# A change to a kernel

A Trainium2 kernel in Tile. Each change is traced through the code before it is run; then its result is given, and at the end why.

## The inputs

From the reference program:

~~~python
D_MODEL = 1024
BATCH = 1
SEQ = 2048
DEPTH = 1
D_INNER = D_MODEL
HEAD_DIM = 64
N_HEADS = D_INNER // HEAD_DIM
N_MIXERS = 2
GRID_W = 64
NA_ROWS = 8
NA_COLS = 16
NA_QBLOCK = 16
NA_KBLOCK = NA_QBLOCK + NA_COLS
DIL_PAIRS = ((128, 1), (512, 4), (2048, 16))
N_DIL_GROUPS = len(DIL_PAIRS)
RMS_EPS = 1e-6
NEG_INF = -1e30
kernel_name = "hybrid_natten_dilated_encoder"
_drawn_inputs = setup_inputs
def setup_inputs(seed: int = 0) -> dict:
    key = jax.random.key(seed)
    ks = jax.random.split(key, 10)
    f32 = jnp.float32
    n_in_a = 4 * D_INNER
    n_in_b = (3 * N_DIL_GROUPS + 1) * D_INNER
    return {
        "x": jax.random.normal(ks[0], (BATCH, SEQ, D_MODEL), f32),
        "norm_0": 1.0 + 0.02 * jax.random.normal(ks[1], (D_MODEL,), f32),
        "w_in_0": jax.random.normal(ks[2], (D_MODEL, n_in_a), f32) * D_MODEL ** -0.5,
        "rpb_0": 0.02 * jax.random.normal(ks[3], (N_HEADS, 2 * NA_ROWS - 1, 2 * NA_COLS - 1), f32),
        "w_out_0": jax.random.normal(ks[4], (D_INNER, D_MODEL), f32) * D_INNER ** -0.5,
        "norm_1": 1.0 + 0.02 * jax.random.normal(ks[5], (D_MODEL,), f32),
        "w_in_1": jax.random.normal(ks[6], (D_MODEL, n_in_b), f32) * D_MODEL ** -0.5,
        "w_out_1": jax.random.normal(ks[7], (D_INNER, D_MODEL), f32) * D_INNER ** -0.5,
        "norm_f": 1.0 + 0.02 * jax.random.normal(ks[8], (D_MODEL,), f32),
    }
def setup_inputs(seed=0):
    import zlib
    import numpy as np
    out = dict(_drawn_inputs(seed))
    spreads = {}
    factors = {'norm_0': 8.0, 'rpb_0': 24.106, 'norm_f': 8.985}
    for name, (base, spread) in spreads.items():
        noise = np.random.default_rng([zlib.crc32(name.encode()), seed]).standard_normal(out[name].shape)
        drawn = base * np.exp(spread * noise) if base else spread * noise
        out[name] = __import__('jax').numpy.asarray(drawn.astype(out[name].dtype))
    for name, factor in factors.items():
        out[name] = (out[name] * factor).astype(out[name].dtype)
    return out
~~~

## The kernel

This version passes the check below. Parts that the changes do not touch are left out, as marked.

~~~python
from contextlib import ExitStack
import numpy as np
import concourse.bass as bass
import concourse.tile as tile
from concourse import mybir
from concourse._compat import with_exitstack
from concourse.masks import make_identity
F32 = mybir.dt.float32
F32R = mybir.dt.float32r
BF16 = mybir.dt.bfloat16
I32 = mybir.dt.int32
AF = mybir.ActivationFunctionType
# ... lines 13 to 15 left out
S, D, H, HD = 2048, 1024, 16, 64
# ... lines 17 to 27 left out
PLAIN = 6
# ... lines 29 to 35 left out
MASK_ALL = sum(sum(n) for n in MASK_N[:2])
LAST_ALL = sum(MASK_N[2])
KINDS = {"q": 0, "k": 4, "v": 8, "g": 12}
def mask_table():
    out = []
    for t, (u0, u1) in enumerate(TYPE_ROWS):
        T = (0, 1, 3)[t]
        for c, (v0, v1) in enumerate(TYPE_COLS):
            C = (0, 1, 3)[c]
# ... lines 45 to 59 left out
def build(ctx, tc, x, xr, xt, wg, rpb, last, w_out, n0, nf, masks, out):
# ... lines 61 to 76 left out
    qp = pool("qp", 2)
    vp = pool("vp", 2)
    vhalf = []
    def vh(shape, dt, nm):
# ... lines 81 to 84 left out
    sp = pool("sp", 2)
    xp = pool("xp", 8)
    mkp = pool("mkp", 1)
    pt = pool("pt", 1)
    mp = pool("mp", 10)
    ep = pool("ep", 2)
# ... lines 91 to 93 left out
    lp = pool("lp", 1)
# ... lines 95 to 103 left out
    for _ in range(8):
# ... lines 105 to 115 left out
    def rsqrt(y, m, n):
# ... lines 117 to 120 left out
        for _ in range(3):
# ... lines 122 to 132 left out
    def load_item(it):
# ... lines 134 to 138 left out
        elif kind == "w":
# ... lines 140 to 142 left out
    def use_item(it):
# ... lines 144 to 149 left out
        elif kind == "w":
# ... lines 151 to 252 left out
    def consume(n, asked=False, turn=False):
        for _ in range(n):
# ... lines 255 to 284 left out
    def must(*keys):
        assert all(k in written for k in keys), keys
        for n in range(len(later) - 1, -1, -1):
            if later[n][1] in keys:
                for _ in range(n + 1):
# ... lines 290 to 295 left out
    def give(kind, hp, c, t, bank_=False):
# ... lines 297 to 300 left out
        to, at = (lambda o: lay(kind, o), of(kind, t)) if bank_ else (lambda o: o, t)
        if kind == "g":
            sg = ev([128, 512], F32, "sg")
            nc.scalar.activation(to(sg), at, AF.Tanh, scale=0.5)
            nc.vector.scalar_tensor_tensor(to(sg), to(sg), 1.0, at, op0=OP.add, op1=OP.mult)
            store(("g", hp, c), 12, lambda: nc.sync.dma_start(sgd[hp][:, s], sg))
            return
        if bank_:
            t = ev([128, 512], F32, kind)
            nc.scalar.activation(to(t), at, AF.Copy, scale=HD ** -0.5 if kind == "q" else 1.0)
        elif kind == "q":
# ... lines 312 to 337 left out
    order7 = (1, 6, 2, 7, 5, 4, 3)
    uses = {1: ("A11", "B11"), 2: ("A12", "B21"), 3: ("S4", "B22"), 4: ("A22", "T4"),
            5: ("S1", "T1"), 6: ("S2", "T2"), 7: ("S3", "T3")}
    quarter = {"A11": 0, "A12": 1, "A21": 2, "A22": 3}
    def seven_products(us, c0, X1, also):
        seq = [(n, P) for n in range(len(us)) for P in order7]
        last = len(us) - 1
        A, F, B, U = {}, {}, {}, {}
        made = [0]
        def load_w(n, f):
            A[n, f] = raw([128, 512], F32, "raw")
            k, j = us[n]
            b = 512 * quarter[f]
            nc.sync.dma_start(A[n, f], wg[KINDS[k] + j, :, b:b + 512])
        def form(n, P):
            src = A[n, uses[P][0]]
# ... lines 354 to 356 left out
        def sum_(n, f):
            a, b, o = {"S1": ("A21", "A22", OP.add), "S2": ("S1", "A11", OP.subtract),
                       "S3": ("A11", "A21", OP.subtract), "S4": ("A12", "S2", OP.subtract)}[f]
            A[n, f] = xp([128, 512], F32, "s") if f in ("S1", "S2") else A[n, {"S3": "A21", "S4": "A12"}[f]]
            nc.vector.tensor_tensor(A[n, f], A[n, a], A[n, b], o)
# ... lines 362 to 374 left out
        def keep(n):
            kind = us[n][0]
            U[n, 1] = ep([128, 512], F32, "p1")
            nc.scalar.activation(lay(kind, U[n, 1]), of(kind, B[n, 1]), AF.Copy)
        def add(n, i, P):
            kind = us[n][0]
            U[n, i] = xp([128, 512], F32, "u")
            nc.vector.tensor_tensor(lay(kind, U[n, i]), of(kind, B[n, P]), lay(kind, U[n, 1]), OP.add)
# ... lines 383 to 389 left out
        def ahead(i, lead=6):
            n, j = divmod(i, 7)
            if j == 5 and n + 2 <= last:
                for f in ("A21", "A22", "A11"):
                    load_w(n + 2, f)
            if j == 0 and n + 1 <= last:
                load_w(n + 1, "A12")
            while made[0] < len(seq) and made[0] <= i + lead:
                form(*seq[made[0]])
                made[0] += 1
            f = {0: "S1", 1: "S2", 2: "S3", 4: "S4"}.get(j)
            if f and n + 1 <= last:
                sum_(n + 1, f)
        def run():
            then = []
            for i, (n, P) in enumerate(seq):
# ... lines 406 to 410 left out
                elif P == 6:
                    add(n, "2", 6)
                elif P == 2:
# ... lines 414 to 417 left out
                elif P == 7:
                    add(n, "3", 7)
                elif P == 5:
                    out_(n, 1, c0 + 1, 5, U[n, "3"], then)
                elif P == 4:
                    out_(n, 1, c0, 4, U[n, 1], then)
                elif P == 3:
                    out_(n, 0, c0 + 1, 3, U[n, "2"], then)
# ... lines 426 to 454 left out
    def split_v(u, a, b, ks=(0, 1), by=None, fresh=True):
        t = VR[u, a, b].rearrange("p (k c) -> p k c", c=256)
        if ks[0] == 0 and (a == 0 if by is None else a == 1) and fresh:
# ... lines 458 to 486 left out
    def stage_one():
        us = [("k", j) for j in range(4)] + [(k, j) for j in range(4) for k in "qg"]
        X1 = {f: [(xs([128, 512], F32R, "h"), xs([128, 512], F32R, "l")) for _ in range(4)]
              for f in ("B12", "B11", "B21", "B22")}
        spot = mkp([128, 3, 512], F32, "spot")
        land = {f: [p([128, n], F32, "land")[:, :512] for _ in range(4)]
                for f, p, n in (("x22", xp, 512), ("x11", vh, 512))}
        land["x12"] = [kp([128, 960], F32, "land")[:, :512] for _ in range(2)] + [xp([128, 512], F32, "land") for _ in range(2)]
        sixth = sixths()
        land["x21"] = [spot[:, k] for k in range(3)] + [lp([128, 512], F32, "land")]
        slots = [(mp, 512)] * 8 + [(sp, 512)] * 2 + sixth[:2] + [(vh, 512)] * 4
        slots += sixth[2:] + [(mp, 512)] * 2 + [(qp, 512)] * 2
        def load(f, k):
            load_x(0, f, k, land[f][k])
        def split(f, t, k, scale=None):
            if f == "T1":
                X1.setdefault(f, []).append((xs([128, 512], F32R, "h"), xs([128, 512], F32R, "l")))
            elif f[0] == "T":
# ... lines 505 to 507 left out
        def load_rows(*hs):
            for t, j in hs:
                rows_in[t, j] = mp([128, 512], F32, "row")
# ... lines 511 to 514 left out
        def also(n, i):
# ... lines 516 to 519 left out
            if m < 8 and i == 2:
                more_rows[m] = xp([128, 512], F32, "row"), xp([128, 512], F32, "row")
# ... lines 522 to 532 left out
            if (n, i) == (-3, 5):
                spot2 = mkp([128, 3, 512], F32, "spot")
                L2["x11"] = [spot2[:, k] for k in range(3)] + [lp([128, 512], F32, "land")]
                for k in range(4):
                    load_x(2, "x11", k, L2["x11"][k])
            if (n, i) == (-2, 2):
                L2["x21"] = [xp([128, 512], F32, "land") for _ in range(4)]
# ... lines 540 to 546 left out
            if n == 0:
                if i == 0:
                    for a, b in ((0, 0), (1, 0), (0, 1)):
                        load_v0(0, a, b)
                    X2["B11"] = [(xs([128, 512], F32R, "h"), xs([128, 512], F32R, "l")) for _ in range(4)]
                    for k in (0, 1):
                        split_to(*X2["B11"][k], L2["x11"][k], None)
                elif i == 1:
                    for a, b in ((1, 1), (0, 2), (1, 2)):
                        load_v0(0, a, b)
                    for k in (2, 3):
                        split_to(*X2["B11"][k], L2["x11"][k], None)
                    split_v(0, 0, 0)
                    split_v(0, 1, 0)
                elif i == 2:
                    X2["B21"] = [(xs([128, 512], F32R, "h"), xs([128, 512], F32R, "l")) for _ in range(4)]
                    split_v(0, 0, 1)
                elif i == 3:
                    split_v(0, 1, 1)
                    L2["x12"] = [vh([128, 512], F32, "land") for _ in range(4)]
# ... lines 567 to 570 left out
                elif i in (4, 5):
                    for k in (0, 1) if i == 4 else (2, 3):
                        split_to(*X2["B21"][k], L2["x21"][k], None)
# ... lines 574 to 581 left out
        load_x(0, "x11", 0, land["x11"][0], parts_[0])
        nc.scalar.activation(onesr, ones, AF.Copy)
        load_v0(0, 1, 0, cols=parts_[0])
        load_x(0, "x11", 0, land["x11"][0], parts_[1])
# ... lines 586 to 588 left out
        for b in (1, 2, 3):
            for j in range(2):
                for a in range(2):
                    if b == 1:
                        load_v0(0, a, b, cols=parts_[j])
                    elif j == 0:
# ... lines 595 to 602 left out
        for k in range(NK):
            if k == 0:
                for h in range(2):
                    if h == 0:
                        split_v(0, 1, 0, (0,), nc.vector)
                    split_to(*(t[:, parts_[h]] for t in X1["B11"][0]), land["x11"][0][:, parts_[h]], gain("x11", 0))
                    if h == 0:
                        split_v(0, 0, 0, (0,), fresh=False)
                    values_of(X1, 0, (2 * h, 2 * h + 1), (0,))
                continue
            elif k == 1:
                split_v(0, 0, 0, (1,))
                split_v(0, 1, 0, (1,))
            elif k in (2, 3):
                split_v(0, 0, 1, (k - 2,))
                split_v(0, 1, 1, (k - 2,))
            elif k % 2 == 0:
# ... lines 620 to 622 left out
            split("B" + f[1:], land[f][k % 4], k % 4, f)
            values_of(X1, 0, (0, 1, 2, 3), (k,))
        for k in range(4):
            split("B12", land["x12"][k], k, "x12")
# ... lines 627 to 631 left out
        for k in range(4):
            split("B22", land["x22"][k], k, "x22")
# ... lines 634 to 655 left out
        for k in range(4):
            y = ev([128, 512], F32, "y")
            a, b, c = land["x11"][k], land["x12"][k], land["x22"][k]
# ... lines 659 to 668 left out
        def t4():
            for k in range(4):
                d = land["x21"][k]
                nc.vector.scalar_tensor_tensor(d, d, gain("x21", k), land["x11"][k], op0=OP.mult, op1=OP.subtract)
        def some(f, x, *ks):
            return lambda: [split(f, land[x][k], k) for k in ks]
        def slot(*is_):
            return lambda: [ahead(i, -1) for i in is_]
        def t1(*ks):
            return lambda: [split("T1", land["x12"][k], k, "x11") for k in ks]
        v = lambda t: lambda: evac_v(1, t, ps[t])
        tile_v(4, some("T2", "x11", 0, 1, 2, 3))
        tile_v(5, v(4), t4, slot(-9), some("T3", "x22", 0, 1))
        tile_v(6, v(5), some("T3", "x22", 2, 3), slot(-8, -7))
# ... lines 683 to 698 left out
    def stage_two():
        x12, x11, x21 = L2["x12"], L2["x11"], L2["x21"]
        x22 = [xp([128, 512], F32, "land") for _ in range(4)]
        sixth = sixths()
        for k in range(4):
            load_x(2, "x22", k, x22[k])
        slots = {"T2": [(mp, 512)] * 8,
                 "T3": [(sp, 512)] * 2 + sixth[:5] + [(lp, 512)],
                 "T4": [(vh, 512)] * 4 + [(mp, 512)] * 2 + [sixth[5], (qp, 512)]}
        def also(n, i):
            if n == 0:
                if i == 0:
                    load_ahead()
                    load_e(0, 0, xp)[0]()
                elif i == 1:
                    load_e(0, 0, xp)[1]()
                    load_masks()
                elif i == 2:
                    for f in load_e(order[1][0], 0, homes=accs):
# ... lines 718 to 735 left out
        def block(f, x, *ks):
            def g():
                if f not in X2:
                    X2[f] = [(xs([128, 512], F32R, "h"), xs([128, 512], F32R, "l")) for _ in range(4)]
# ... lines 740 to 769 left out
        def t1(*ks):
            def g():
                for k in ks:
                    split_to(*X2["B12"][k], x12[k], None)
                X2["T1"] = X2["B12"]
            return g
        pair(0, (8, 9), both(w(0, 3), lambda: spread_rstd(3)), both(lw(1, 0), block("B12", x12, 0, 1)), block("B12", x12, 2, 3),
             block("B22", x22, 0, 1))
        pair(0, (10, 11), both(v(0, 8, 9), block("B22", x22, 2, 3)), t123(0), t123(1), lw(1, 1))
# ... lines 779 to 782 left out
        pair(1, (14,), both(v(1, 13), form("T3", x22, 0)), form("T3", x22, 1))
        pair(1, (15,), both(v(1, 14), lambda: ahead(-9, -1)), form("T3", x22, 2), form("T3", x22, 3))
# ... lines 785 to 789 left out
        for k in range(4):
            hh[k, 2], hl[k, 2] = X2["B11"][k]
            hh[k, 3], hl[k, 3] = X2["B12"][k]
            hh[4 + k, 2], hl[4 + k, 2] = X2["B21"][k]
            hh[4 + k, 3], hl[4 + k, 3] = X2["B22"][k]
# ... lines 795 to 814 left out
    KT, VT, QT, EM, SG, E = {}, {}, {}, {}, {}, {}
# ... lines 816 to 833 left out
    def load_q(p, T):
        must(("q", p, T))
        def queries():
            QT[p, T] = qp([128, 512], F32, "q")
# ... lines 838 to 845 left out
    def load_sg(p, T):
        must(("g", p, T))
        SG[p, T] = sp([128, 512], F32, "sgt")
        nc.sync.dma_start(SG[p, T], sgd[p][:, T * 512:T * 512 + 512])
    def load_e(p, ty, pool_=None, homes=None):
        r0, r1 = (4, 15) if ty == 0 else (0, 15)
        def rows(s):
            t = (homes[s] if homes else (pool_ or ep)([128, 512], F32, "e"))[:, :480]
            E[p, s] = t.rearrange("p (u v) -> p u v", v=32)
            nc.sync.dma_start(t[:, r0 * 32:r1 * 32], rpb[2 * p + s][:, r0 * 32:r1 * 32])
        return [lambda: rows(0), lambda: rows(1)]
    def bias(p, ty, cty):
# ... lines 858 to 861 left out
        for s in range(2):
            t = mp([128, 512], F32, "em")[:, :n]
            EM[p, ty, cty, s] = t
            (nc.gpsimd if attending[0] or not s else nc.vector).tensor_tensor(
                sh(t), E[p, s][:, u0 + 4:u1 + 4, v0 + 8:v1 + 8].rearrange("p u (s v) -> p s u v", v=8), sh(MK[0][:, m0:m0 + n]), OP.add)
    def load_last(p):
        if p % 2:
            ts = [mp([128, 512], F32, "em") for _ in range(6)]
        else:
            m = mkp([128, 1536], F32, "em")
            e = [ep([128, 512], F32, "em") for _ in range(2)]
            ts = [m[:, :288], m[:, 288:576], m[:, 576:960], m[:, 960:1344], e[0], e[1]]
        fs = []
        at = 0
        for cty, n in enumerate(MASK_N[2]):
            for s in range(2):
                EM[p, 2, cty, s] = t = ts.pop(0)[:, :n]
                fs.append(lambda t=t, a=at, n=n, s=s: nc.sync.dma_start(t, last[2 * p + s, :, a:a + n]))
            at += n
        return fs
    X, PT, O, ST = {}, {}, {}, {}
    def scores(i, between=None):
# ... lines 884 to 896 left out
        for j, (C, pst) in enumerate(got):
            n = (r1 - r0) * width(C)
            X[i, C] = [xp([128, 512], F32, f"x{s}")[:, :n] for s in range(2)]
# ... lines 900 to 923 left out
    def places(m):
        p, T = order[m]
        put, at = {}, [1024, 1024]
        for C in range(4):
# ... lines 928 to 932 left out
            for blk in part:
                for s in range(2):
                    h = blk[2] // 64
                    put[C, blk[0], s, h] = at[h]
                    at[h] += 64
        return put
    def turns(m):
# ... lines 940 to 949 left out
        for b in range(2):
# ... lines 951 to 965 left out
            for n in range(max(len(l) for l in lists)):
                for h in range(2):
                    if n < len(lists[h]):
                        o, C, s, at = lists[h][n]
                        q = slice(64 * h, 64 * h + 64)
                        nc.tensor.transpose(banks_[o // 512, h][:k, o % 512:o % 512 + 64], X[2 * m + b, C][s][q, at:at + k], ident[q, q])
# ... lines 972 to 974 left out
    def values(i):
# ... lines 976 to 983 left out
        for C in cs:
            X.pop((i, C))
            full, part = split(C)
            for b, (strip, _, q0, nq) in enumerate(full + part):
                for s in range(2):
                    h = slice(q0 // 64, (q0 + nq) // 64)
                    at = put[C, strip, s, h.start]
                    to = o[s * 64:s * 64 + 64, C * 128 + q0:C * 128 + q0 + nq]
                    nc.tensor.matmul(to.rearrange("d (h q) -> d h q", q=64) if nq > 64 else to,
                                     vt[:k, strip, s * 64:s * 64 + 64], t[:k, h, at:at + 64] if nq > 64 else t[:k, h.start, at:at + 64],
                                     start=b == 0, stop=b == len(full + part) - 1, skip_group_check=True)
        if cs[1] == 3:
            del VT[p, T]
            og = ev([128, 512], F32, "og")
            nc.vector.tensor_tensor(og, o, SG.pop((p, T)), OP.mult)
            def keep():
                nc.sync.dma_start(ogd[T][:, :, slot(T, p)], og.rearrange("p (i q) -> p i q", i=4))
                written.add(("og", p, T))
                stored_at[p, T] = clock[0]
            store(("og", p, T), 4, keep)
    late = {}
    def late_loads():
        for j in range(2):
            nc.sync.dma_start(accs[j], bass.AP(tensor=nf.tensor, offset=nf.offset + 512 * j,
                                               ap=[[0, 128], [1, 512]]))
            store(("nf", j), 36, lambda j=j: nc.scalar.activation(accs[j], accs[j], AF.Copy, scale=float(D) ** 0.5 * NF_SCALE))
        late["nf"] = accs
    RES, G, Y = {}, {}, {}
    tiles = S // 128
    def og_ready(n):
        T = n // 4
        return all(("og", p, T) in written and clock[0] - stored_at[p, T] >= 12 for p in range(NP))
    def load_og(n):
        T, i = divmod(n, 4)
        must(*[("og", p, T) for p in range(NP)])
        G[n] = t = wp([128, NK, 128], F32, "ograw")
        nc.sync.dma_start(t, ogd[T][:, i])
    def load_res(n, j):
        RES[n, j] = rbp([128, 512], F32, "xr")
        nc.sync.dma_start(RES[n, j], x[n * 128:n * 128 + 128, 512 * j:512 * j + 512])
    def split_og(n):
        t = G[n]
        state["event"] = clock[0]
        h, l = wp([128, NK, 128], F32R, "gh"), wp([128, NK, 128], F32R, "gl")
        for j in range(2):
            s = slice(4 * j, 4 * j + 4)
            nc.scalar.activation(h[:, s], t[:, s], AF.Copy)
            nc.vector.tensor_tensor(l[:, s], t[:, s], h[:, s].bitcast(F32), OP.subtract)
        G[n] = [(h[:, i], l[:, i]) for i in range(NK)]
    squared = [0]
    def add_rows(n, j, ps):
        xr = RES.pop((n, j))
        state["event"] = clock[0]
        if n not in Y:
            Y[n] = [None, None], tiny.tile([128, 8], F32, name="st3")
        y, st = (raw if j and n < 3 else ev)([128, 512], F32, "y"), Y[n][1]
        Y[n][0][j] = y
        if n == tiles - 1:
            cut = [slice(0, 256), slice(256, 512)] if j else [slice(0, 512)]
            for s in cut:
                nc.vector.tensor_tensor(y[:, s], ps[:, s], xr[:, s], OP.add)
            for k, s in enumerate(cut):
                to = st[:, (j if k == 0 else 5):(j if k == 0 else 5) + 1]
                nc.scalar.activation(xr[:, s], y[:, s], AF.Square, scale=0.5 ** 0.5, accum_out=to)
            if j == 0:
                nc.vector.tensor_scalar(st[:, 6:7], st[:, 0:1], 0.5 * D * EPS, None, op0=OP.add)
                nc.scalar.activation(st[:, 7:8], st[:, 6:7], AF.Sqrt)
            else:
                nc.vector.tensor_scalar(st[:, 7:8], st[:, 1:2], st[:, 6:7], None, op0=OP.add)
            w = ev([128, 512], F32, "yw")
            nc.vector.scalar_tensor_tensor(w, y, 0.5 ** 0.5 / NF_SCALE, late["nf"][j], op0=OP.mult, op1=OP.mult)
            Y[n][0][j] = w
            squared[0] += 1
            return
        nc.vector.tensor_tensor(y, ps, xr, OP.add)
        def square():
            nc.scalar.activation(xr, y, AF.Square, scale=0.5 ** 0.5, accum_out=st[:, j:j + 1])
            squared[0] += 1
        store(("y", n, j), 5, square)
    def finish(n):
        y, st = Y[n]
        h, r, a = st[:, 2:3], st[:, 3:4], st[:, 4:5]
        def root():
            if n == tiles - 1:
# ... lines 1068 to 1074 stand in the diff
                nc.vector.tensor_scalar(r, r, 0.5 ** 0.5 / NF_SCALE, None, op0=OP.mult)
                return
            nc.vector.tensor_scalar(h, st[:, 0:1], st[:, 1:2], 0.5 * D * EPS, op0=OP.add, op1=OP.add)
            nc.vector.tensor_scalar(a.bitcast(I32), h.bitcast(I32), 1, None, op0=OP.arith_shift_right)
            nc.vector.tensor_scalar(r.bitcast(I32), a.bitcast(I32), -1, 0x5EDFFFF9, op0=OP.mult, op1=OP.add)
            nc.vector.scalar_tensor_tensor(a, r, h, r, op0=OP.mult, op1=OP.mult)
            nc.vector.scalar_tensor_tensor(r, a, 0.5 * ROOT[1], r, op0=OP.subtract, op1=OP.mult)
            nc.vector.scalar_tensor_tensor(a, r, h, r, op0=OP.mult, op1=OP.mult)
            nc.vector.scalar_tensor_tensor(a, a, 10 / (3 * ROOT_K), a, op0=OP.subtract, op1=OP.mult)
            nc.vector.scalar_tensor_tensor(r, a, 5 / ROOT_K ** 2, r, op0=OP.add, op1=OP.mult)
        def scale():
            if n == tiles - 1:
                nc.scalar.activation(y[0], y[0], AF.Copy, scale=r)
                nc.vector.tensor_scalar(y[1], y[1], r, None, op0=OP.mult)
            else:
                for j in range(2):
                    nc.vector.scalar_tensor_tensor(y[j], y[j], r, late["nf"][j], op0=OP.mult, op1=OP.mult)
        def send():
            for j in range(2):
                (nc.scalar if n == tiles - 1 and j == 0 else nc.sync).dma_start(
                    out[n * 128:n * 128 + 128, 512 * j:512 * j + 512], y[j])
        if ended[0]:
            store(("y", n), 12, root)
            store(("y", n), 24, scale)
            store(("y", n), 44, send)
        else:
            roots.append((clock[0] + 8, n, root, scale, send))
    roots = []
    ended = [False]
    def run_roots(most=99):
        while roots and most and (roots[0][0] <= clock[0] or ended[0]):
            most -= 1
            _, n, root, scale, send = roots.pop(0)
            root()
            store(("y", n), 18, scale)
            store(("y", n), 36, send)
    turns_ = [(0, 0), (1, 0), (2, 0), (0, 1), (1, 1), (2, 1)] + [(n, j) for n in range(3, PLAIN) for j in range(2)]
    place = {}
    for k, (n, j) in enumerate(turns_):
        place.setdefault(n, k)
    ready = dict(loaded=2, split=1, res=RES_EARLY)
    def rows_due():
        n = ready["split"]
        return (n < ready["loaded"] and "turn" in ready and place[n] <= ready["turn"] + 3 and now() - late["loaded_at"][n] >= 40 \
                and sum(1 if hasattr(g, "rearrange") else 2 for g in G.values()) <= 6)
    def split_rows():
        n = ready["split"]
        if rows_due():
            split_og(n)
            ready["split"] += 1
            return True
    def outputs():
        loaded_at = late["loaded_at"] = {0: -1e9, 1: -1e9}
        def more_rows():
            load_res(*turns_[ready["res"]])
            ready["res"] += 1
        def ahead(k, i=0):
            n = ready["loaded"]
            if n < PLAIN and place[n] <= k + 4 and og_ready(n):
                load_og(n)
                loaded_at[n] = now()
                ready["loaded"] += 1
            if ready["res"] < min(squared[0] + RES_BUFS, k + 3, len(turns_)):
                more_rows()
            n = ready["split"]
            ready["turn"] = k
            if ended[0] and n < ready["loaded"] and place[n] <= k + 2 and now() - loaded_at[n] >= 28:
                split_og(n)
                ready["split"] += 1
        for k, (n, j) in enumerate(turns_):
            while n >= ready["loaded"]:
                ahead(k)
                if n >= ready["loaded"]:
                    yield None
            while n >= ready["split"]:
                split_og(ready["split"])
                ready["split"] += 1
            p = bank(512, "po")
            who = {slot(n // 4, q): q for q in range(NP)}
            for i in range(NK):
                gh, gl = G[n][i]
                q = who[i]
                while (q, j) not in woh:
                    consume(1, True)
                if k < 6 and i % 2 == 0:
                    consume(1)
                nc.tensor.matmul(p, gh, woh[q, j], start=(i == 0), stop=False)
                yield 1
                nc.tensor.matmul(p, gl, woh[q, j], start=False, stop=False)
                yield 1
                nc.tensor.matmul(p, gh, wol[q, j], start=False, stop=(i == NK - 1))
                yield 1
                ahead(k, i)
            while k >= ready["res"]:
                more_rows()
            add_rows(n, j, p)
            if j == 1:
                del G[n]
                finish(n)
    PAIRS = [(n, n + 1) for n in range(PLAIN, tiles - 2, 2)] + [(tiles - 1, tiles - 2)]
    A, F, B, U, R, T4 = {}, {}, {}, {}, {}, {}
    quarters = {"B11": (0, 0), "B12": (0, 1), "B21": (1, 0), "B22": (1, 1)}
    def load_quarter(f, k, to):
        r, c = quarters[f]
        R[f, k] = to
        nc.sync.dma_start(to, w_out[(4 * r + k) * 128:(4 * r + k + 1) * 128, c * 512:c * 512 + 512])
# ... lines 1181 to 1191 stand in the diff
            nc.gpsimd.tensor_tensor(R["B11", k], R["B12", k], R["B11", k], OP.subtract)
    def sums_T23(ks):
        for k in ks:
            nc.gpsimd.tensor_tensor(R["B12", k], R["B22", k], R["B12", k], OP.subtract)
            nc.gpsimd.tensor_tensor(R["B22", k], R["B22", k], R["B11", k], OP.subtract)
    def sum_T4():
        for k in range(4):
            nc.vector.tensor_tensor(R["B21", k], R["B21", k], R["B22", k], OP.subtract)
    TF = {}
    plain_of = {"B11": (0, 0), "B21": (1, 0), "B22": (1, 1)}
    def split_quarter(f, homes):
        src = {"T1": "B11", "T2": "B22", "T3": "B12", "T4": "B21"}[f]
        TF[f] = []
        for k in range(4):
            h, l = homes.pop(0), homes.pop(0)
            t, h, l = R[src, k], h() if callable(h) else h, l() if callable(l) else l
            nc.scalar.activation(h, t, AF.Copy)
            nc.vector.tensor_tensor(l, t, h.bitcast(F32), OP.subtract)
            TF[f].append((h, l))
    def fresh(p, n=512):
        return lambda: p([128, n], F32R, "t")[:, :512]
    def load_rows_of(m, f):
        n, half = PAIRS[m][int(f[1]) - 1], int(f[2]) - 1
        T, i = divmod(n, 4)
        must(*[("og", p, T) for p in range(NP) if slot(T, p) // 4 == half])
        A[m, f] = raw([128, 512], F32, "raw")
        nc.sync.dma_start(A[m, f].rearrange("p (k q) -> p k q", k=4), ogd[T][:, i, 4 * half:4 * half + 4])
    def form_rows(m, P):
        src = A[m, uses[P][0]]
        F[m, P] = t = wp([128, 2, 512], F32R, "f")
        nc.scalar.activation(t[:, 0], src, AF.Copy)
        nc.vector.tensor_tensor(t[:, 1], src, t[:, 0].bitcast(F32), OP.subtract)
# ... lines 1224 to 1231 stand in the diff
        nc.sync.dma_start(RES[n, k], x[n * 128:n * 128 + 128, 512 * k:512 * k + 512])
    def rows_product(m, P):
        n0, n1 = PAIRS[m]
        if P in (1, 6, 5):
            B[m, P] = bank(512, "py")
            for Q in {1: (2,), 6: (7, 4), 5: (3,)}[P]:
                B[m, Q] = B[m, P]
        t = F.pop((m, P))
        f = uses[P][1]
        for k in range(4):
            c = slice(k * 128, k * 128 + 128)
            xh, xl = TF[f][k]
            for i, (a, b) in enumerate(((0, xh), (0, xl), (1, xh))):
                nc.tensor.matmul(B[m, P], t[:, a, c], b, start=P in (1, 6, 5) and k == 0 and i == 0, stop=k == 3 and i == 2,
# ... lines 1246 to 1252 stand in the diff
        elif P in (6, 7):
            U[m, P] = xp([128, 512], F32, "u")
            nc.vector.tensor_tensor(U[m, P], B[m, P], U[m, 1], OP.add)
            to = (n0, 1) if P == 6 else (n1, 1)
            r = RES.pop(to)
            nc.gpsimd.tensor_tensor(U[m, P], U[m, P], r, OP.add)
            RES[to] = U[m, P]
            if P == 7:
                r = RES.pop((n1, 0))
                nc.gpsimd.tensor_tensor(U[m, 1], U[m, 1], r, OP.add)
                RES[n1, 0] = U[m, 1]
        elif P == 5:
            add_rows(n1, 1, B[m, 5])
        elif P == 4:
            add_rows(n1, 0, B[m, 4])
            finish(n1)
        else:
            add_rows(n0, 1, B[m, 3])
            finish(n0)
# ... lines 1272 to 1315 stand in the diff
                    for f, a in sorted(todo.pop(d), key=lambda e: e[0] is form_rows):
                        f(*a)
    cycles = len(order)
    dense, end_of_it = 16.5, 24
    amount = [dense] * 25
    first = 16
    amount[0] -= first / 2
    amount[1] += first
    for m in range(8, 24):
        amount[m] += 1.5 if m % 2 == 0 else -1.5
    calm_debt = 3
    amount += [(96 * (12 - len(units_two)) + 48 * PLAIN - sum(amount) - first - end_of_it) / (cycles - 25)] * (cycles - 25) + [end_of_it]
    fill = projections()
    outs = outputs()
    credit = [0.0]
    alive = [True]
    def feed(n, calm=0):
        credit[0] += n
        while credit[0] > 0 or credit[0] > -calm_debt and clock[0] - state["event"] < calm:
            if alive[0]:
                got = next(fill, None)
                if got is None:
                    alive[0] = False
                    continue
            else:
                got = next(outs, None)
                if got is None:
                    due(max(credit[0], 0.0))
                    credit[0] = min(credit[0], 0.0)
                    return
            credit[0] -= got
            due(got)
    def later_loads(fs, lag, step):
        for k, f in enumerate(fs):
            store(("load",), lag + k * step, f)
    def all_loads():
        while any(e[1][0] == "load" for e in later):
            later.pop(0)[2]()
    def next_sums(m):
        return next((n for n in range(m + 1, cycles) if order[n][1] < 2), None)
    def begin(m):
        all_loads()
        quiet[0] = False
# ... lines 1359 to 1369 stand in the diff
            nx = order[m + 1]
            later_loads([load_q(*nx), load_k(*nx)], 7, 5)
            if nx[1] == 3:
                later_loads(load_last(nx[0]), 3, 1.5)
        if m == 0:
            bias(0, 0, 2)
            tables(1, 0, 1)
    def tables(m, *ctys):
        p, T = order[m]
        for cty in ctys:
            bias(p, ROW_TYPE[T], cty)
    pair_steps = range(10, 24, 2)
    stage_one()
    stage_two()
    attending[0] = True
    for m in range(cycles + 1):
        a = amount[m] - 8
        begin(m)
        feed(8)
        if m:
            due_here = []
            quiet[0] = True
            if a < 12 and m > 8 and m % 2:
                normalise(2 * m - 1, True, lambda: due_here.append(split_rows() or consume(1, turn=True)))
# ... lines 1394 to 1402 stand in the diff
                run_roots(1)
            for k in range(3):
                if m == 1 and k == 2:
                    pass
                elif a > 12 or not any(due_here) and (k < 1 or k < 2 and m > 8 and m % 2 == 0):
                    got = split_rows()
                    due_here.append(got)
                    if not got:
                        consume(1, turn=True)
                    elif a < 12 and m % 2 == 0 and len(items) - state["used"] == 8:
                        feed(a * 0.2)
                        consume(1, turn=True)
                feed(a * 0.2)
        else:
# ... lines 1417 to 1422 stand in the diff
            first_sums = m + 2 if m + 2 in pair_steps else m + 1 if sums and m + 1 not in pair_steps else None
            if first_sums:
                after = tiny.tile([128, 12], F32, name="st")
                nc.gpsimd.tensor_scalar(after[:88, 0:1], PT[m - 1][:88, 1, 0:1], ones[:88, 0:1], 1.0, op0=OP.mult, op1=OP.mult)
                tables(first_sums, 0, 1)
# ... lines 1428 to 1436 stand in the diff
            if m == 0:
                feed(first)
            scores(2 * m + 1, lambda: normalise(2 * m))
            if m == 0:
                consume(2, turn=True)
# ... lines 1442 to 1447 stand in the diff
                for f in load_e(order[n][0], ROW_TYPE[order[n][1]], homes=accs if n >= 8 and n % 4 == 0 else None):
                    f()
        if m == 20:
            late_loads()
    ended[0] = quiet[0] = True
# ... lines 1453 to 1460 stand in the diff
    import concourse.bacc as _bacc
    import ml_dtypes
    from concourse.bass_utils import run_bass_kernel_spmd as _run
    x = np.asarray(inputs["x"]).reshape(S, D)
    xp = x.reshape(4, 8, 8, 8, D).transpose(0, 2, 1, 3, 4).reshape(S, D)
    xc = x.reshape(ROWS, 8, 8, D).transpose(0, 2, 1, 3).reshape(S, D)
    pad = np.zeros((H, RPB_ROWS, RPB_W), np.asarray(inputs["rpb_0"]).dtype)
    pad[:, 6:6 + 2 * KH - 1, :2 * KW - 1] = np.asarray(inputs["rpb_0"])
    pad = pad.reshape(H, -1)
    spread = np.stack([pad[:, (9 - r) * RPB_W + 7 - c:][:, :480] for h in range(0, 16, 8) for r in range(8) for c in range(h, h + 8)],
                      axis=1)
    masks = mask_table()
    u0, u1 = TYPE_ROWS[2]
    last, at = [], MASK_ALL
    for (v0, v1), n in zip(TYPE_COLS, MASK_N[2]):
        t = spread.reshape(H, 128, 15, 32)[:, :, u0 + 4:u1 + 4, v0 + 8:v1 + 8]
        t = t.reshape(H, 128, u1 - u0, (v1 - v0) // 8, 8).transpose(0, 1, 3, 2, 4).reshape(H, 128, n)
        last.append(np.where(masks[:, at:at + n] == 0, t, np.float32(NEG)))
        at += n
    w = np.asarray(inputs["w_in_0"]).reshape(NK, 128, NU, 256).transpose(2, 1, 0, 3)
    wg = np.array([w[u] if KINDS["v"] <= u < KINDS["g"] else w[u].reshape(128, NK, 2, 128).transpose(0, 2, 1, 3).reshape(128, NK, 256)
                   for u in range(NU)]).reshape(NU, 128, 2 * D)
    arrays = {
        "x": np.ascontiguousarray(xp),
        "xr": np.ascontiguousarray(xc),
        "xt": np.ascontiguousarray(xc.T),
        "wg": np.ascontiguousarray(wg),
        "rpb": np.ascontiguousarray(spread),
        "last": np.ascontiguousarray(np.concatenate(last, axis=2)),
        "w_out": np.ascontiguousarray(np.asarray(inputs["w_out_0"])),
        "n0": np.ascontiguousarray(np.asarray(inputs["norm_0"]).reshape(NK, 128).T),
        "nf": np.ascontiguousarray(np.asarray(inputs["norm_f"])),
        "masks": masks[:, :MASK_ALL].astype(ml_dtypes.bfloat16),
    }
    nc = _bacc.Bacc("TRN2", target_bir_lowering=False, num_devices=1, dynamic_dma_scratch_size=2048)
    args = [nc.dram_tensor(f"in_{n}_dram", a.shape, mybir.dt.from_np(a.dtype), kind="ExternalInput").ap()
            for n, a in arrays.items()]
    args.append(nc.dram_tensor("out_0_dram", (S, D), F32, kind="ExternalOutput").ap())
    with tile.TileContext(nc) as tc:
        build(tc, *args)
    r = _run(nc, [{f"in_{n}_dram": a for n, a in arrays.items()}], core_ids=[0])
    y = r.results[0]["out_0_dram"].reshape(4, 8, 8, 8, D).transpose(0, 2, 1, 3, 4)
    return np.ascontiguousarray(y).reshape(1, S, D)
~~~

## The check

Each version is built for the chip and then run in the instruction-level simulator with its race detector on. The run must end, and the outputs must be finite and agree with the reference within bounds. A version can fail by a data race, a semaphore race, a deadlock, NaN or inf, wrong values, a read of memory that it has not written, or a refusal by the build. The simulator fills memory that was never written with NaN and refuses most reads of bytes that still belong to an earlier tile. Tile gives a tile its slot at its first write; tiles of one tag take their slots in the order in which the code first writes them, while other ready work may be reordered; a deadlock over slots is found when the kernel is built.

## Change 1, to the kernel above

~~~diff
--- before.py
+++ after.py
@@ -1068,7 +1068,7 @@
                 nc.scalar.activation(h, st[:, 5:6], AF.Sqrt, bias=st[:, 7:8], scale=1.0)
                 nc.vector.reciprocal(r, h)
                 return
-            if ended[0]:
+            if n >= PLAIN:
                 nc.vector.tensor_scalar(h, st[:, 0:1], st[:, 1:2], 0.5 * D * EPS, op0=OP.add, op1=OP.add)
                 nc.scalar.activation(h, h, AF.Sqrt)
                 nc.vector.reciprocal(r, h)
@@ -1181,11 +1181,11 @@
     def land_first():
         spot = mkp([128, 3, 512], F32, "land")
         homes = [spot[:, i] for i in range(3)] + [kp([128, 960], F32, "land")[:, :512]]
-        homes += [mp([128, 512], F32, "land") for _ in range(4)] + [qp([128, 512], F32, "land"), sp([128, 512], F32, "land")]
-        which = [(f, k) for f in ("B12", "B11") for k in range(4)] + [("B22", 0), ("B22", 1)]
+        homes += [mp([128, 512], F32, "land") for _ in range(4)] + [p([128, 512], F32, "land") for p in (qp, sp, lp)]
+        which = [(f, k) for f in ("B12", "B11") for k in range(4)] + [("B22", k) for k in range(3)]
         return [lambda w=w, h=h: load_quarter(*w, h) for w, h in zip(which, homes)]
     def land_rest():
-        for w in [("B22", 2), ("B22", 3)] + [("B21", k) for k in range(4)]:
+        for w in [("B22", 3)] + [("B21", k) for k in range(4)]:
             load_quarter(*w, mp([128, 512], F32, "land"))
     def sum_T1():
         for k in range(4):
@@ -1224,8 +1224,8 @@
     def sum_rows(m, f):
         a, b, o = {"S1": ("A21", "A22", OP.add), "S2": ("S1", "A11", OP.subtract),
                    "S3": ("A11", "A21", OP.subtract), "S4": ("A12", "S2", OP.subtract)}[f]
-        A[m, f] = xp([128, 512], F32, "s") if f in ("S1", "S2") else A[m, {"S3": "A21", "S4": "A12"}[f]]
-        nc.gpsimd.tensor_tensor(A[m, f], A[m, a], A[m, b], o)
+        A[m, f] = xp([128, 512], F32, "s") if f in ("S1", "S2") else A[m, {"S3": "A21", "S4": "S2"}[f]]
+        nc.vector.tensor_tensor(A[m, f], A[m, a], A[m, b], o)
     def load_rest_of(m, j, k):
         n = PAIRS[m][j]
         RES[n, k] = (qp if (j, k) == (1, 0) else rbp)([128, 512], F32, "xr")
@@ -1246,7 +1246,7 @@
                                  skip_group_check=True)
                 due(1)
         if P == 1:
-            U[m, 1] = ep([128, 512], F32, "p1")
+            U[m, 1] = (xp if m == 2 else ep)([128, 512], F32, "p1")
             nc.scalar.activation(U[m, 1], B[m, 1], AF.Copy)
         elif P == 2:
             add_rows(n0, 0, B[m, 2])
@@ -1272,44 +1272,41 @@
     def rows_by_seven():
         for f, (r, c) in plain_of.items():
             TF[f] = [(woh[4 * r + k, c], wol[4 * r + k, c]) for k in range(4)]
-        seq = [(0, 1), (1, 1), (0, 2), (1, 2)] + [(m, P) for m in (0, 1) for P in order7 if P not in (1, 2)]
-        seq += [(m, P) for m in range(2, len(PAIRS)) for P in order7]
+        E = 3 if PLAIN <= 6 else 2
+        seq = [(m, P) for P in (1, 2) for m in range(E)] + [(m, P) for m in range(E) for P in order7 if P not in (1, 2)]
+        seq += [(m, P) for m in range(E, len(PAIRS)) for P in order7]
         at = {s: i for i, s in enumerate(seq)}
         todo = {}
         def on(i, f, *a):
             todo.setdefault(i, []).append((f, a))
         for i, s in enumerate(seq):
-            if i >= 4:
+            if i >= 2 * E:
                 on(i - 3, form_rows, *s)
         for m in range(len(PAIRS)):
-            s = at[m, 6] if m < 2 else at[m, 1]
-            first = s - (5 if m == 1 else 7)
-            if m:
-                if m == 1:
-                    names = ((first, "A21"), (first, "A22"))
-                else:
-                    names = ((first, "A21"), (first, "A22"), (first + 2, "A11"), (first + 3, "A12"))
-                for i, f in names:
-                    on(i, load_rows_of, m, f)
-                for i, f in ((2, "S1"), (2, "S2"), (2, "S3"), (3, "S4")) if m == 1 else ((4, "S1"), (4, "S2"), (5, "S3"), (7, "S4")):
-                    on(first + i, sum_rows, m, f)
-            for d, j, k in ((-2, 0, 1), (-2, 0, 0), (-1, 1, 1), (0, 1, 0)):
-                if m > 1:
-                    on(s + d, load_rest_of, m, j, k)
-                elif (j, k) != (0, 0) and (m, j, k) != (0, 0, 1):
-                    on(s + d, load_rest_of, m, j, k)
-        for f in ("S1", "S2", "S3", "S4"):
-            sum_rows(0, f)
-        sum_T4()
+            s = at[m, 6] - (m >= E)
+            loads = {0: (), 1: ((-7, "A21"), (-6, "A22")), 2: ((-7, "A21"), (-6, "A22"), (-6, "A11"), (-6, "A12"))}
+            for d, f in loads.get(m, ((-7, "A21"), (-7, "A22"), (-6, "A11"), (-4, "A12"))):
+                on(s + d, load_rows_of, m, f)
+            for d, f in ((-4, "S1"), (-4, "S2"), (-3 if m < E else -2, "S3"), (-2 if m < E else -1, "S4")):
+                on(s + d, sum_rows, m, f)
+            rest = ((-3, 1, 0), (-2, 0, 1), (-1, 1, 1)) if m == 0 else ((-3, 1, 0), (-3, 0, 1), (-2, 1, 1)) if m < E else                 ((-2, 0, 1), (-2, 0, 0), (-1, 1, 0), (0, 1, 1))
+            for d, j, k in rest:
+                on(s + d, load_rest_of, m, j, k)
+        for f in ("A21", "A22"):
+            load_rows_of(0, f)
+        for m in range(E):
+            load_rest_of(m, 0, 0)
         split_quarter("T2", [a[k, 1] for k in range(4) for a in (woh, wol)])
         sixth = sixths()
-        split_quarter("T3", [fresh(lp)] + [fresh(vh)] * 2 + [fresh(sp)] + sixth[:4])
         for i, (m, P) in enumerate(seq):
             rows_product(m, P)
             if i == 0:
+                sum_T4()
+                split_quarter("T3", [fresh(lp)] + [fresh(vh)] * 2 + [fresh(sp)] + sixth[:4])
+            if i == 3:
                 spot = mkp([128, 3, 512], F32R, "t1")
                 split_quarter("T1", [spot[:, j] for j in range(3)] + [fresh(kp, 960)] + sixth[4:6] + [fresh(vh)] * 2)
-            if i == 1:
+            if i == 5:
                 split_quarter("T4", [fresh(mp)] * 6 + [fresh(kp, 960), fresh(mp)])
             for d in sorted(todo):
                 if d <= i:
@@ -1359,11 +1356,10 @@
         if m >= 1:
             later_loads([lambda: load_sg(*order[m - 1])], 1, 0)
         if m == cycles - 1:
-            later_loads(land_first(), 1, 0.7)
+            later_loads([lambda: [f() for f in land_first()]], 1.5, 0)
+            later_loads([lambda f=f, i=i: load_rows_of(i, f) for i in ((2, 0, 1) if PLAIN <= 6 else (0, 1)) for f in ("A11", "A12")], 10, 0.5)
         if m == cycles:
             later_loads([land_rest], 4, 0)
-            later_loads([lambda f=f, i=i: load_rows_of(i, f) for f in ("A11", "A12") for i in range(2)], 6, 0.5)
-            later_loads([lambda f=f: load_rows_of(0, f) for f in ("A21", "A22")], 10, 0.5)
         if m < cycles:
             later_loads([lambda: load_v(*order[m])], 4, 0)
         if m + 1 < cycles:
@@ -1394,9 +1390,7 @@
             else:
                 normalise(2 * m - 1, True)
             if m == cycles:
-                sum_T1()
-                sums_T23(range(2))
-                sums_T23(range(2, 4))
+                sums_T23(range(1, 4))
             if a > 12:
                 run_roots()
             elif not rows_due():
@@ -1417,6 +1411,9 @@
             feed(a * 0.6)
         quiet[0] = False
         feed(a * 0.4, 8 if a > 12 else 4)
+        if m == cycles:
+            for n in range(3 if PLAIN <= 6 else 2):
+                form_rows(n, 1)
         sums = next_sums(m) == m + 1
         if m:
             turns(m - 1)
@@ -1428,9 +1425,11 @@
         if m == cycles:
             all_loads()
             feed(6)
-            for s in ((0, 1), (1, 1), (0, 2), (1, 2)):
-                form_rows(*s)
+            for n in range(3 if PLAIN <= 6 else 2):
+                form_rows(n, 2)
         else:
+            if m == cycles - 1:
+                sum_T1()
             scores(2 * m)
             if sums:
                 tables(m + 1, 2)
@@ -1442,6 +1441,8 @@
         if m:
             values(2 * m - 2)
             values(2 * m - 1)
+        if m == cycles - 1:
+            sums_T23((0,))
         runs[0] += 1
         for n in range(2, 24):
             if n < 8 and m == n - 2 or n == 8 and m == 5 or n in pair_steps and m == n - 3:
@@ -1453,8 +1454,6 @@
     store(("roots",), 8, run_roots)
     while next(outs, 0) != 0:
         due(1)
-    for e in ((0, 0, 0), (1, 0, 0), (0, 0, 1)):
-        load_rest_of(*e)
     rows_by_seven()
     due(1e9)
 def kernel(**inputs):
~~~

### Trace

1. The hunks in order.
- `root()`: the Sqrt path is chosen by `n >= PLAIN` instead of `ended[0]`.
- `land_first`/`land_rest`: quarter ("B22", 2) moves from an `mp` tile to `lp`; `land_rest` falls to five `mp` tiles.
- `sum_rows`: S4 is written into S2's tile instead of A12's; GpSimd becomes Vector.
- `rows_product`: `p1` for m == 2 comes from `xp`.
- `rows_by_seven`: E = 3, with a new sequence and new times for loads (`raw`), sums (`xp`), rests (`rbp`, `qp`) and splits.
- `begin`: `land_first` is one batch; six `raw` loads for A11/A12 of m = 2, 0, 1 move to step `cycles - 1`.
- Main loop: `sum_T1` and `sums_T23((0,))` move to step `cycles - 1`; six forms run in two groups of three.
- Tail: the old `load_rest_of` calls go.

2. Root. Rows with n < PLAIN now always use the shift-and-multiply root, already used for them while `ended[0]` was false. It writes the same `r`, and `scale` multiplies by the same `late["nf"]`. Rows n >= PLAIN are finished only after `ended[0]`, so their path is as before; the last tile returns earlier. Closed.

3. Sequence. PLAIN = 6 and tiles = 16 give pairs (6,7), (8,9), (10,11), (12,13), (15,14). `seq` is (0,1),(1,1),(2,1),(0,2),(1,2),(2,2), then 6,7,5,4,3 for m = 0 at 6..10, m = 1 at 11..15, m = 2 at 16..20; m = 3 is at 21..27 and m = 4 at 28..34.

4. Does S4 destroy S2 before product 6 is formed? `A[m, "S4"]` now names S2's tile, and `form_rows(m, 6)` reads S2. Forms are at index minus 3.
- m = 0: S1, S2 at 2; form 6 at 3; S3 at 3; S4 at 4.
- m = 2: sums at 12, 12, 13, 14; form 6 at 13.
- m = 3: s = 21; sums at 17, 17, 19, 20; form 6 at 19.
- m = 4: s = 28; sums at 24, 24, 26, 27; form 6 at 26.
The form of 6 is always one key earlier than S4, and `for d in sorted(todo)` goes upward. Within a key, forms come last: S3 at 3 precedes form 6 but writes A21, which S1 has already used. Form 7 reads S3 at 4. Tile orders the Scalar read against the Vector overwrite. Closed.

5. A11 and A12. For m = 2 they are loaded twice: once for products 1 and 2, again at key 10 for S2 (12), S3 (13) and S4 (14). For m = 3, A11 comes at 15 before form 1 at 18, and A12 at 17 before form 2 at 20 and S4 at 20. For m = 0 and 1 the early tiles remain. Every name is bound before its reader.

6. Could `raw` deadlock? Its count is left out, so the live total is formed. Six early tiles are followed by A21, A22 of m = 0, after forms (2,1) and (2,2) released two: six live. A21 of m = 1 at 4 follows A11's last read at 3. A22 at 5 follows A12's last read, S4 at 4. At 9 and 10, A21 and A22 of m = 2 find those of m = 0 read for the last time at 4 and 6; A11, A12 at 10 find those of m = 1 finished at 8 and 9. At 14, form (1,7) at 9 and form (1,4) at 11 have released two; 15 and 17 follow S3 at 13 and S4 at 14. At 21, 21, 22, 24 the releases were at 14, 16, 19 and 20. The total remains six, which the old code also held (A11, A12 of two pairs, A21, A22 of one). Closed.

7. Landing and T sums. At step 31 the batch loads B12 into the `mkp` spot and `kp`, B11 into four `mp`, B22 0..2 into `qp`, `sp`, `lp`. `begin(31)` queues it at lag 1.5 and `feed(8)` advances the clock past that, so `sum_T1`'s names exist. Could `sum_T1` wait on a landing that waits on the scores behind it? The spot would need `mkp` still held by the last bias table. The loading pattern of `load_e` puts T = 3 last; `order` itself is left out. An odd last pair uses six `mp` tiles, and six plus four landing tiles is exactly `mp`'s 10; an even one would hold `mkp`. This is the least visible point: the printed sizes favour odd, but do not prove it.

8. T arithmetic. `sum_T1` sets B11 = B12 - B11 before `sums_T23((0,))` overwrites B12[0]; indices 1..3 follow at step 32, after `land_rest` (lag 4, inside `feed(8)`) names B22[3]. T4 reads B22 and B21 after that. T2 is split before product (0,6), T3 at i = 0, T1 at i = 3, T4 at i = 5; their first products are at 6, 7, 8, 9. Each home list gives eight tiles. `fresh(lp)` needs B22[2] released: its last reader is `sum_T4`, called just before. Closed.

9. `wp` and forms. Six `f` tiles are now held before the products, against four. Do the plain rows still need `load_og`/`split_og` behind them? The `amount` total counts `48 * PLAIN` matmuls, with only `end_of_it` in the last step, so the last plain row should already be split (two tiles): about eight in all. `rows_due` lets up to six plus two, so eight is in keeping with it. The pool's size is left out; no cycle follows from printed lines, since the remaining plain matmuls do not depend on the forms.

10. `xp`, `ep`, `ev`. `ep` has 2 slots, so the third simultaneous `p1` goes to `xp`. Around key 7: `p1` of m = 2, S1 and S2 of m = 1, U 6 and U 7 of m = 0, at most the last S tile of m = 0; below 8. `ev` holds y of rows 6, 8, 10 early, then three of pair 0: six where five stood. Its size is left out; row 7 can finish with five, so a cycle is not shown.

11. RES. Three `rbp` tiles up front, as before. For m = 0, (7,0) goes to `qp` at 3, (6,1) at 4, (7,1) at 5; products 6 and 7 read them at i = 6, 7. The squares that release the first tiles are stored five clocks after the add, within the next product's twelve matmuls. For m = 3: 19, 19, 20, 21 against reads at 22 to 24. Nothing is popped unloaded.

12. Legality and banks. `sum_rows` on Vector has two SBUF inputs in whole 128-partition tiles, starting in the same quadrant, as the Trainium skill's VectorE page asks. Three `py` banks are open for products 1 and 2, each with its own start; the PSUM page confines that clearing to one bank. GpSimd touches only SBUF.

13. Weighing. The riskiest new access is S4 over S2, closed by form 6 at index minus 3 against S4 at index minus 2. The remaining doubt is slot deadlock in `wp`, `ev` or `mkp`, whose deciding lines are left out; nothing printed leads to one. A pass is forecast.

Verdict before the run: it passes the check (chance of passing: 75 in 100).

### Result

The version passed the check.

## Why change 1 passed

A near version deadlocked:

~~~text
DeadlockException: Deadlock detected!
Tile t_11127 (needed by I-11129, InstActivation from kernel.py::1208) is waiting for a slot of tag 'lp' of pool 'lp' (bufs=1); all of that tag's slots are held by land_10725.
If the tiles on a line above must be live at the same time, raise bufs= for their tag or give some of them another tag.
  line 1499, in kernel: with tile.TileContext(nc) as tc:
~~~

From that version to this one:

~~~diff
--- before.py
+++ after.py
@@ -1302,10 +1302,9 @@
             rows_product(m, P)
             if i == 0:
+                sum_T4()
                 split_quarter("T3", [fresh(lp)] + [fresh(vh)] * 2 + [fresh(sp)] + sixth[:4])
             if i == 3:
                 spot = mkp([128, 3, 512], F32R, "t1")
                 split_quarter("T1", [spot[:, j] for j in range(3)] + [fresh(kp, 960)] + sixth[4:6] + [fresh(vh)] * 2)
-            if i == 1:
-                sum_T4()
             if i == 5:
                 split_quarter("T4", [fresh(mp)] * 6 + [fresh(kp, 960), fresh(mp)])
~~~

The weakest place is pool `lp`, which the message gives as `bufs=1`. `land_first` now puts ("B22", 2) into an `lp` tile, and `split_quarter("T3", [fresh(lp)] + ...)` takes its first home from the same pool. The slot can pass on only after the last access to the landing tile. `sums_T23` reads B22 to form T3 in B12, then overwrites B22 with T2. The split of T2 reads R["B22", k] by its `src` table, and the final access of B22's contents is in `sum_T4`, which subtracts `R["B22", k]` from `R["B21", k]`.

The passing version calls `sum_T4()` immediately before that split at i == 0, so every access to the landing tile is already in the program when `fresh(lp)` is first written.

The near version called it at i == 1. There the Activation that first writes `fresh(lp)` came earlier in the code than a remaining reader of `land_10725`. The message shows exactly this: `t_11127` waits for the `lp` slot held by `land_10725`. The rule is that a one-slot tag's old tile must have its last access in the code before the next tile's first write where that access would otherwise stand behind work that needs this write. In the kernel before the change, B22's quarters 2 and 3 were in `mp`, and `sum_T4()` ran before the T3 split anyway.

On a chip. No chip run of this version is shown, and a pass in the simulator leaves that open.

The trace in hindsight. The forecast was right. Step 8 decided it: "`fresh(lp)` needs B22[2] released: its last reader is `sum_T4`, called just before." The near run confirms that dependence.

Step 6's six holds as an upper bound: each later `raw` load follows the last read of an earlier tile, so at most six are live, although the number dips below six in between.

The result settles the slot doubts of steps 7, 9 and 10 (`mkp`, `wp`, `ev`) for the build; those steps rested on left-out pool sizes and on the left-out `order`.

To carry over. When a landing buffer moves into a one-slot pool that a later tile also uses, check that the landed tile's last reader stands in the code before that later tile's first write.
